# A change to a kernel

A Trainium2 kernel in raw Bass. Each change is traced through the code before it is run; then its result is given, and at the end why.

## The inputs

From the reference program:

~~~python
D_MODEL = 1024
BATCH = 1
SEQ = 256
DEPTH = 1
GRID_W = 64
CTX_LEN = 256
NH_M = 4
DQK_M = D_MODEL // 8
DV_M = D_MODEL // 4
MLSTM_CHUNK = 128
NH_D = 8
DH_D = D_MODEL // 16
Q_BLOCK = 128
ROPE_BASE = 10000.0
N_EXPERTS = 32
TOP_K = 4
D_FF = D_MODEL
SWIGLU_LIMIT = 7.0
SWIGLU_ALPHA = 1.702
EXPERT_BLOCK = 128
NORM_EPS = 1e-6
SPLIT_SIZES = (NH_M * DQK_M, NH_M * DQK_M, NH_M * DV_M, 4 * NH_M, NH_M * DV_M,
               NH_D * 2 * DH_D, NH_D * 2 * DH_D, NH_D * 2 * DH_D, D_MODEL, D_MODEL)
IN_COLS = sum(SPLIT_SIZES)
DEPTH_2 = 2
N_META = 16
BLOCK = 128
PAD = BLOCK - N_META
D_RNN = D_MODEL
LRU_BLOCKS = 8
LRU_BS = D_RNN // LRU_BLOCKS
LRU_C = 8.0
CONV_A = 4
N_Q_HEADS = 16
N_KV_HEADS = 2
HEAD_DIM = 64
Q_PER_KV = N_Q_HEADS // N_KV_HEADS
WINDOW = 128
Q_DIM = N_Q_HEADS * HEAD_DIM
KV_DIM = N_KV_HEADS * HEAD_DIM
EVEN_IN = 2 * D_RNN + Q_DIM + 2 * KV_DIM
EVEN_MIX = D_RNN + Q_DIM
D_SSM = 2 * D_MODEL
SSD_HEADDIM = 64
SSD_HEADS = D_SSM // SSD_HEADDIM
def setup_inputs(seed=0):
    out = dict(first_inputs(seed))
    for name, value in second_inputs(seed + 1).items():
        if name != "x":
            out[name + "_2"] = value
    return out
def setup_inputs(seed=0):
    import zlib
    import numpy as np
    out = dict(_drawn_inputs(seed))
    spreads = {}
    factors = {'mlstm_norm_g': 15.088,
     'diff_norm_g': 9.536,
     'router_b': 3.156,
     'exp_b1': 8.0,
     'exp_b2': 37.553,
     'l0_lru_b_a_2': 40.372,
     'l0_lru_b_x_2': 8.0,
     'l0_ffn_conv_b_2': 5.439,
     'l1_ssm_conv_b_2': 7.747,
     'l1_ffn_conv_b_2': 8.0,
     'norm2_g': 2.673}
    for name, (base, spread) in spreads.items():
        noise = np.random.default_rng([zlib.crc32(name.encode()), seed]).standard_normal(out[name].shape)
        drawn = base * np.exp(spread * noise) if base else spread * noise
        out[name] = jnp.asarray(drawn.astype(out[name].dtype))
    for name, factor in factors.items():
        out[name] = (out[name] * factor).astype(out[name].dtype)
    return out
~~~

## The kernel

This version passes the check below. Parts that the changes do not touch are left out, as marked.

~~~python
import math
from contextlib import ExitStack
import concourse.bass as bass
from concourse import mybir
import numpy as np
F32 = mybir.dt.float32
I32 = mybir.dt.int32
U32 = mybir.dt.uint32
ALU = mybir.AluOpType
ACT = mybir.ActivationFunctionType
AX_X = mybir.AxisListType.X
P = 128
# ... lines 13 to 18 left out
NH_D, DH_D = 8, 64
# ... lines 20 to 113 left out
CONST, NCONST = layout([
    ("ident", P), ("ones", P), ("eps", 1), ("eps2", 1), ("before", P), ("perm", P), ("mask", 2 * 512), ("cos", T), ("sin", T),
# ... lines 116 to 119 left out
def constants():
# ... lines 121 to 125 left out
    put("ident", p == j)
# ... lines 127 to 286 left out
        self.eng, self.sem, self.n = eng, sem, 0
# ... lines 288 to 293 left out
        self.eng, self.sem, self.i, self.per, self.n = eng, sem, i, per, 0
# ... lines 295 to 303 left out
def program(nc, dram, out):
    with ExitStack() as ctx:
# ... lines 306 to 308 left out
        def sem(name):
            if name not in sems:
                sems[name] = ctx.enter_context(nc.semaphore(name))
            return sems[name]
# ... lines 313 to 318 left out
        small = sb("small", [P, 512])
        bank = ctx.enter_context(nc.psum_tensor("bank", [P, 8, 512], F32))
# ... lines 321 to 342 left out
        ident, ones = cst("ident"), cst("ones")
# ... lines 344 to 556 left out
        def wide_sums(i):
            name, n = WIDE[i]
            if name in ("v", "dv"):
                return kd.rearrange("p a b -> p (a b)").rearrange("p (i q m) -> p i q m", i=4, q=KT // 2)
            room = {"dk": og.rearrange("p a b -> p (a b)"), "o": arena[:, rows:rows + 4 * KT // 2 * P]}
            room = room.get(name, kd.rearrange("p a b -> p (a b)")[:, 0:4 * KT // 2 * P])
# ... lines 563 to 610 left out
        def phase(eng, n):
            arrive(eng)
            eng.wait_ge(sem("phase"), 4 * n)
        def more_barrier(eng, n):
            eng.drain().then_inc(sem("more_phase"), 1)
            eng.wait_ge(sem("more_phase"), 3 * n)
        def gate_bank(n):
            alone = n < 10 or n in (12, 13)
            return bank[:, 7 if alone or n % 2 else 6, 0:T], alone
        lat = slice(0, T)
        ada = take(2, 512, at=KT * 2 * T)
        u = take(KT, 2 * T)
        qm = take(4, T)
        km = take(4, 2 * T)
        vm_at = Place.at
        vm = take(4, D)
        og = take(KT, T)
        qd = take(NH_D, T)
        kd = take(NH_D, 2 * T)
        vd = take(4, D)
        aout = take(KT, T)
        work = Place.at
        ctxT = qd
        sq = vd
        squares = sq.rearrange("p a (b c) -> p (a b) c", c=512)
        ulat = aout.rearrange("p a b -> p (a b)").rearrange("p (i q t) -> p i q t", i=4, q=KT // 2)
        bout = take(KT, T, at=vm_at)
        rs = small[:, :]
        tmp = small[:, :].rearrange("p (a b) -> p a b", a=2)
        crow = take(2, 2, T)
        rows = Place.at
        uall = arena[:, rows:rows + 4 * KT // 2 * T].rearrange("p (i q t) -> p i q t", i=4, q=KT // 2)
        Place.at += 2 * KT * T
        mrow = take(2, 2 * T)
        gates_at = work - KT * T - 4 * D
        grow = take(2, 2, 2 * T, at=gates_at)
        brow = take(2, 2 * T, at=gates_at + 2048)
        arow = take(2, 2 * T, at=gates_at + 3072)
        E2 = take(2, 4, T, at=rows)
        PM = take(2, 4, T, at=rows + 2048)
        emt = take(2, T, at=rows + 4096)
        dinv = take(T, at=rows + 4608)
        dabs = take(T, at=rows + 4864)
        cact = sb("cact", [P, 2 * KT, 16])
        ctmp = sb("ctmp", [P, 2 * KT])
        A1 = sb("A1", [P, 2, KT])
        A2 = sb("A2", [P, KT])
        rsc = sb("rsc", [P, TT])
        rconst = sb("rconst", [P, NE])
        fin_g = sb("fin_g", [P, KT])
        fin_w2 = sb("fin_w2", [P, KT])
        fin_w = sb("fin_w", [P, KT])
        fin_inv = sb("fin_inv", [P, KT])
        gtok = sb("gtok", [P, 4, 16])
        gt1 = sb("gt1", [P, 4, 16])
        gt2 = sb("gt2", [P, 4, 16])
        gt3 = sb("gt3", [P, 4, 16])
        acol = sb("acol", [P, 2, 4, 4])
        lamc = sb("lamc", [P, 8])
        dg = sb("dg", [P, KT])
        mx = sb("mx", [P, 4])
        nm = sb("nm", [P, 2, 4])
        den = sb("den", [P, 2, 4])
# ... lines 674 to 680 stand in the diff
        tmg = take(T, at=work + 512)
        y1 = qd
        xe = take(2, KT, CHUNK * GROUP, at=0)
        u2T = take(KT, T, at=0)
        sq2 = take(KT, T, at=2048)
        def turn_bank(t, b):
            return 2 * t + b
        b1r = take(2 * FF, at=2048)
        b2r = take(D, at=24576)
        ht = take(2, 512, at=4096)
        hg = take(2, 256, at=5120)
        hl = take(2, 256, at=5632)
        sgm = take(2, 256, at=6144)
        actT = take(2, KT, 2 * GROUP, at=6656)
        sel = take(2, TT, CHUNK * GROUP, at=7680)
        third = take(KT, GROUP, at=7680 + 512)
        assert chunk_due(0) is None and chunk_due(1) is None
        selg = take(2, TT, P, at=8704)
        u2tok = take(TT, D, at=13312)
        ys = take(2, D, at=23552)
        sgT = take(2, T, at=25600)
        b1P = take(2 * KT, NE, at=26112)
        Place.at = 30720
        actwarm = take(1)
        lg = take(TT, NE)
        top = take(TT, 8)
        topf = take(TT, 8)
        chosen = take(TT, 2 * NE)
        ntop = take(TT)
        gsum = take(TT)
        pg = take(TT, 2 * NE)
        gp = take(TT, 2 * NE)
        keys = take(NE)
        above = take(NE)
        key = take(1)
        total = take(1)
        rank = take(1)
        perm = take(2 * NE)
        over = take(NE)
        most_f = take(1)
        slots = take(GROUP * max(CAPACITY))
        assert Place.at <= ARENA
        rs2 = small[:, 0:T]
        pgT = small[:, T:2 * T]
        order_i = sb("order_i", [P, NE], I32)
        topi = sb("topi", [P, TT, 8], U32)
        most_i = sb("most_i", [P, 1], I32)
        Place.at = 0
        ub = take(KT, L)
        sqb = take(KT, L)
        ym_at = Place.at
        ym = take(KT, L)
        rsb = take(L)
        second = Place.at
        ga = take(KT, L)
        xr = take(KT, L + 3)
        MIX_ROOM = (second, Place.at)
        assert MIX_ROOM[0] + 4 * KT * (L // 2) <= MIX_ROOM[1] and MIX_ROOM[1] + 4 * KT * P <= Place.at + 2 * KT * L
        xc = take(KT, L)
        rg = take(KT, L)
        ig = take(KT, L)
        wlru = take(2, 8, P)
        q0 = take(KT, T)
# ... lines 744 to 778 left out
        diag = small[:, :].rearrange("p (h t) -> p h t", h=SH)
# ... lines 780 to 798 left out
        def wide_out(i):
# ... lines 800 to 804 left out
            dst = {"k": km, "o": og, "dq": qd, "dk": kd}[name][:, 2 * n:2 * n + 2, :]
# ... lines 806 to 867 left out
        def _(act):
# ... lines 869 to 901 left out
            copy_tiles(1, lambda n: qm[:, 2 + n, :], T)
            act.wait_ge(sem("gate_step"), 2)
            chain(act.activation(gt1[:, :, :], gtok[:, :, :], ACT.Abs))
            act.activation(gt1[:, :, :], gt1[:, :, :], ACT.Exp, scale=-1.0).then_inc(sem("gate_step"), 1)
            def wide_first(i):
                h = wide_width(i)
                act.wait_ge(sem("wide_done"), wide_done(i, "m2"))
                act.activation(wide_out(i)[0], wide_place(h)("m1").unsqueeze(1).to_broadcast([P, 2, h]), ACT.Copy)\
                   .then_inc(sem("seven_first"), 1)
            for i, (name, n) in enumerate(WIDE):
                if (name, n) == ("v", 0):
                    act.wait_ge(sem("gate_step"), 5)
                    for d in range(2):
                        for kind in range(2):
                            ins = act.activation(grow[0:4, d, kind, :], bank[0:4, 4 + 2 * d + kind, :], ACT.Copy)
                    ins.then_inc(sem("gate_step"), 1)
                if (name, n) == ("dv", 0):
                    act.wait_ge(sem("gate_step"), 8)
                    act.activation(acol[:, :, :, :], bank[:, 4, 0:32].rearrange("p (a b c) -> p a b c", a=2, b=4),
                                   ACT.Copy).then_inc(sem("gate_step"), 1)
                wide_first(i)
                if name == "o":
                    act.wait_ge(sem("wide_read"), 3 * i + 3)
                    act.activation(og[:, 2 * n:2 * n + 2, :], og[:, 2 * n:2 * n + 2, :], ACT.Sigmoid)
            at.unit += len(WIDE)
            def decay(i):
                act.wait_ge(sem("arg_ready"), i + 1)
                if i >= 2:
                    act.wait_ge(sem("m_fin"), i - 1)
                act.activation(E2[:, i % 2, :, :], E2[:, i % 2, :, :], ACT.Exp)
                act.activation(emt[:, i % 2, :], bank[:, 2 + i % 2, T:2 * T], ACT.Exp).then_inc(sem("decay_ready"), 1)
            def gate_copy(n):
                free = tile_out(act, at, n % 2 == 1)[1]
                act.activation(u[:, n, T:2 * T] if n < 8 else gb[:, n - 8, :], gate_bank(n)[0], ACT.Copy).then_inc(free, 1)
            decay(0)
            for i in range(8):
                if i < 7:
                    decay(i + 1)
                if i % 2 == 0:
                    at.unit += 2
                gate_copy(i)
                if i % 2 == 1:
                    at.unit += 2
                if i == 3:
                    act.wait_ge(sem("unit_used"), at.unit)
                    act.activation(ada[:, 0, :], bank[:, 6, :], ACT.Copy)\
                       .then_inc(sem("ada_copied"), 1)
                act.wait_ge(sem("m_sums"), i + 1)
                act.activation(dabs, bank[:, 5, 0:T], ACT.Abs).then_inc(sem("dabs_ready"), 1)
            phase(act, 1)
            act.activation(ada[:, 1, :], bank[:, 6, :], ACT.Copy).then_inc(sem("ada_copied"), 1)
            norm_squares(act, lambda k: aout[:, k, :], lambda k: sq8[:, k, :])
            act.wait_ge(sem("out_gated"), 1)
            gate_copy(8)
            act.wait_ge(sem("head_sums"), 1)
            act.activation(rs8[:, 0:4, :], bank[:, 0:2, :].rearrange("p a (b c) -> p (a b) c", c=T), ACT.Sqrt,
                           bias=cst("eps"), scale=1.0 / DV_M).then_inc(sem("head_root"), 1)
            act.wait_ge(sem("lambda_step"), 2)
            act.activation(lamc[:, 2:4], bank[:, 4, 0:2], ACT.Exp).then_inc(sem("lambda_step"), 1)
            gate_copy(9)
            gate_copy(10)
            phase(act, 2)
            gate_copy(11)
# ... lines 965 to 985 stand in the diff
            gate_copy(12)
            act.wait_ge(sem("head_sums"), 2)
            act.activation(rs8[:, :, :], bank[:, 0:4, :].rearrange("p a (b c) -> p (a b) c", c=T), ACT.Sqrt,
                           bias=cst("eps"), scale=1.0 / (2 * DH_D)).then_inc(sem("head_root"), 1)
            for n in range(13, 16):
                gate_copy(n)
            phase(act, 4)
            act.wait_ge(sem("bank_read0"), at.out // NL)
            act.wait_ge(sem("bank_read1"), at.out // NL)
            for n in range(8):
                act.activation(u[:, n, T:2 * T], u[:, n, T:2 * T], ACT.Sigmoid).then_inc(sem("gate_sig"), 1)
                act.activation(gb[:, n, :], gb[:, n, :], ACT.Sigmoid).then_inc(sem("gate_sig"), 1)
            for n in range(16):
                tile_skip(at, n % 2 == 1)
            def sqrt_table():
                act.activation(lamc[:, 6:7], cst("eps"), ACT.Sqrt)
            act.activation(fin_w[:, :], fin_w2[:, :], ACT.Sqrt)
            act.wait_ge(sem("merged"), 1)
            for k in range(KT):
                tile_taken(act, at, k % 2 == 1)
                act.activation(sq2[:, k, :], xT[:, k, :], ACT.Square)
                act.activation(u2T[:, k, :], xT[:, k, :], ACT.Copy, scale=A2[:, k:k + 1]).then_inc(sem("squares"), 1)
            at.norm += 1
            act.wait_ge(sem("norm_sum"), at.norm)
            act.activation(rsc[:, :], bank[:, NB_NORM, 0:TT], ACT.Sqrt, bias=cst("eps"), scale=1.0 / D)\
               .then_inc(sem("norm_root"), 1)
            act.activation(lamc[:, 7:8], cst("eps"), ACT.Exp)
            act.wait_ge(sem("u2_turned"), 1)
            for t in range(TT):
                for b in range(2):
                    act.activation(u2tok[:, t, b * 512:(b + 1) * 512], bank[:, turn_bank(t, b), :], ACT.Copy)\
                       .then_inc(sem("u2tok_ready"), 1)
            for t in range(TT):
                act.wait_ge(sem("top_negated"), t + 1)
                act.activation(pg[:, t, 0:NE], lg[:, t, :], ACT.Exp, bias=ntop[:, t:t + 1])\
                   .then_inc(sem("gate_exps"), 1)
            for i, (ka, kb) in enumerate(LEAD_PARTS):
                act.wait_ge(sem("gathered"), i + 1)
                for k in range(ka, kb):
                    ins = act.activation(xe[:, 0, k, 0:LEAD], bank[:, i, (k - ka) * LEAD:(k - ka + 1) * LEAD], ACT.Identity,
                                         bias=mod[:, 24 + k, 0:1])
                ins.then_inc(sem("xe_ready"), 1)
            act.wait_ge(sem("route_step"), 6)
            act.activation(pgT[0:2 * NE, :], bank[0:2 * NE, 6, 0:T], ACT.Copy).then_inc(sem("pgT_ready"), 1)
            def gathered(c, b, at_bank):
                act.wait_ge(sem("gathered"), NLEAD + 4 * c + b + 1)
                if c >= 2:
                    act.wait_ge(sem("w1_group"), CHUNK * (c - 1))
                lead = LEAD if c == 0 else 0
                for k in (2 * b, 2 * b + 1):
                    ins = act.activation(xe[:, c % 2, k, lead:], bank[:, at_bank, (k % 2) * 256 + lead:(k % 2 + 1) * 256],
                                         ACT.Identity, bias=mod[:, 24 + k, 0:1])
                ins.then_inc(sem("xe_ready"), 1)
            def gates_turned(q):
                act.wait_ge(sem("sg_turned"), q + 1)
                if q >= 2:
                    act.wait_ge(sem("quad_added"), q - 1)
                act.activation(sgT[:, q % 2, :], bank[:, 6 if q == QUADS - 1 else 7, 0:T], ACT.Copy)\
                   .then_inc(sem("sgT_ready"), 1)
            def results(n):
                act.wait_ge(sem("w2_item"), n + 1)
                for i, g in enumerate(ITEMS[n][1]):
                    if g // QUAD >= 2:
# ... lines 1049 to 1364 left out
        def _(dve):
            at = Count()
            chain = Chain(dve, sem("dve_chain"))
# ... lines 1368 to 1426 left out
            def rotation(n):
                x = qd[:, n, :] if n < NH_D else kd[:, n - NH_D, lat]
# ... lines 1429 to 1474 left out
            for i, (name, n) in enumerate(WIDE):
# ... lines 1476 to 1487 left out
                if name == "dk" and n >= 1 or (name, n) == ("o", 0):
                    heads = NH_D + 2 * (i - WIDE_AT["dk", 1])
                    rotation(heads)
                    rotation(heads + 1)
            def decay_args(i):
                h, d = i // 2, i % 2
                dve.wait_ge(sem("m_rows"), i + 1)
                for c in range(4):
                    ins = dve.tensor_scalar(E2[:, i % 2, c, :], bank[:, 2 + i % 2, 0:T], acol[:, d, c, h:h + 1], 0.0,
                                            ALU.add, ALU.min)
                ins.then_inc(sem("arg_ready"), 1)
            def weights(i):
                dve.wait_ge(sem("decay_ready"), i + 1)
                mask = cst("mask", (i % 2) * 512, 512).rearrange("p (a b) -> p a b", a=2)
                chain(dve.tensor_tensor(E2[:, i % 2, 0:2, :], E2[:, i % 2, 0:2, :], mask, ALU.mult))
                if i >= 2:
                    dve.wait_ge(sem("m_sums"), i - 1)
                for b in range(2):
                    ins = dve.scalar_tensor_tensor(
                        out=PM[:, i % 2, 2 * b:2 * b + 2, :], in0=bank[:, b, :].rearrange("p (a b) -> p a b", a=2),
                        scalar=P ** -0.5, in1=E2[:, i % 2, 2 * b:2 * b + 2, :], op0=ALU.mult, op1=ALU.mult)
                ins.then_inc(sem("m_weights"), 1)
            def divide(i):
                h, d = i // 2, i % 2
                dve.wait_ge(sem("dabs_ready"), i + 1)
                chain(dve.tensor_tensor(dinv, dabs, emt[:, i % 2, :], ALU.max))
                chain(dve.reciprocal(dinv, dinv))
                for j in range(2):
                    dst = aout[:, 2 * h + j, :] if d == 0 else tmp[:, j, :]
                    ins = dve.tensor_tensor(dst, bank[:, 4, j * T:(j + 1) * T], dinv, ALU.mult)
                ins.then_inc(sem("m_fin"), 1)
                dve.wait_ge(sem("m_fin"), i + 1)
                if d == 1:
                    chain(dve.tensor_tensor(aout[:, 2 * h:2 * h + 2, :], aout[:, 2 * h:2 * h + 2, :], tmp, ALU.add))
            dve.wait_ge(sem("gate_step"), 9)
            decay_args(0)
            for i in range(8):
                if i < 7:
                    decay_args(i + 1)
                weights(i)
                if i > 0:
                    divide(i - 1)
            divide(7)
            phase(dve, 1)
            for j in range(2):
                ins = dve.tensor_tensor(lamc[:, j:j + 1], prm("lam_p", 2 * j), prm("lam_p", 2 * j + 1), ALU.mult)
            ins.then_inc(sem("lambda_step"), 1)
            dve.wait_ge(sem("squares"), 2 * KT)
            dve.tensor_tensor(aout[:, :, :], aout[:, :, :], og[:, :, :], ALU.mult).then_inc(sem("out_gated"), 1)
            dve.wait_ge(sem("out_gated"), 1)
            modulation(1, 2)
            modulation(2, 3)
            chain(dve.scalar_tensor_tensor(out=A2[:, :], in0=mod[:, 32:40, 0], scalar=1.0,
                                           in1=prm("norm2_g", 0, 8), op0=ALU.add, op1=ALU.mult))
            chain(dve.tensor_tensor(fin_g[:, :], prm("final_g", 0, 8), prm("l0_pre", 0, 8), ALU.mult))
            chain(dve.tensor_tensor(fin_w2[:, :], prm("final_g", 0, 8), prm("final_g", 0, 8), ALU.mult))
            chain(dve.tensor_scalar(fin_w2[:, :], fin_w2[:, :], EPS, None, ALU.add))
            chain(dve.reciprocal(fin_inv[:, :], fin_w2[:, :]))
            dve.wait_ge(sem("head_root"), 1)
            chain(dve.reciprocal(rs8[:, 0:4, :], rs8[:, 0:4, :]))
            for k in range(KT):
                ins = dve.scalar_tensor_tensor(out=aout[:, k, :], in0=aout[:, k, :], scalar=prm("mnorm_g", k),
                                               in1=rs8[:, k // 2, :], op0=ALU.mult, op1=ALU.mult)
            chain(ins)
            phase(dve, 2)
# ... lines 1553 to 1577 stand in the diff
                chain(dve.reciprocal(rs8[:, k, :], rs8[:, k, :]))
                dve.scalar_tensor_tensor(out=bout[:, k, :], in0=bout[:, k, :], scalar=dg[:, k:k + 1],
                                         in1=rs8[:, k, :], op0=ALU.mult, op1=ALU.mult).then_inc(sem("bout_normed"), 1)
            phase(dve, 4)
            at.unit, at.tile, at.out = MERGE0
            for p in range(4):
                for branch in range(2):
                    for c in range(2):
                        n = 2 * p + c
                        dve.wait_ge(sem("gate_sig"), 2 * n + branch + 1)
                        o, free = tile_out(dve, at, c == 1)
                        y = y1[:, n, :]
                        if branch == 0:
                            dve.tensor_tensor(y, o[:, 0:T], u[:, n, T:2 * T], ALU.mult).then_inc(free, 1)
                        else:
                            dve.tensor_tensor(tmg, o[:, 0:T], gb[:, n, :], ALU.mult).then_inc(free, 1)
                            dve.wait_ge(free, (at.out + 1) // NL)
                            chain(dve.tensor_tensor(y, y, tmg, ALU.add))
            dve.wait_ge(sem("route_const"), 1)
            chain(dve.tensor_tensor(rconst[:, :], bank[:, 4, 0:NE], prm("router_b", 0, NE), ALU.add))
            dve.drain().then_inc(sem("merged"), 1)
            for k in range(8):
                o, free = tile_out(dve, at, k % 2 == 1)
                dve.scalar_tensor_tensor(out=xT[:, k, :], in0=o[:, 0:T], scalar=mod[:, 16 + k, 0:1], in1=xT[:, k, :],
                                         op0=ALU.mult, op1=ALU.add).then_inc(free, 1)
            norm_inverse(dve, at, chain, rsc[:, :])
            dve.wait_ge(sem("route_step"), 1)
            for t in range(TT):
                chain(dve.scalar_tensor_tensor(out=lg[:, t, :], in0=bank[:, 4, t * NE:(t + 1) * NE], scalar=rsc[:, t:t + 1],
                                               in1=rconst[:, :], op0=ALU.mult, op1=ALU.add))
                chain(dve.max(top[:, t, :], lg[:, t, :]))
                chain(dve.max_index(topi[:, t, :], top[:, t, :], lg[:, t, :]))
                chain(dve.tensor_copy(topf[:, t, :], topi[:, t, :]))
                dve.tensor_scalar(ntop[:, t:t + 1], top[:, t, 0:1], -1.0, None, ALU.mult).then_inc(sem("top_negated"), 1)
                chain(dve.tensor_scalar(chosen[:, t, :], cst("iota"), topf[:, t, 0:1], None, ALU.is_equal))
                for j in range(1, TOPK):
                    ins = dve.scalar_tensor_tensor(out=chosen[:, t, :], in0=cst("iota"), scalar=topf[:, t, j:j + 1],
                                                   in1=chosen[:, t, :], op0=ALU.is_equal, op1=ALU.add)
                    if j < TOPK - 1:
                        chain(ins)
                ins.then_inc(sem("chosen_ready"), 1)
            dve.wait_ge(sem("chosen_ready"), TT)
            dve.wait_ge(sem("route_step"), 2)
            for t in range(TT):
                chain(dve.scalar_tensor_tensor(out=pg[:, t, NE:2 * NE], in0=bank[:, 5, t * NE:(t + 1) * NE], scalar=1.0,
                                               in1=chosen[:, t, 0:NE], op0=ALU.add, op1=ALU.mult))
                chain(dve.tensor_scalar(pg[:, t, NE:2 * NE], pg[:, t, NE:2 * NE], -1.0, None, ALU.add))
            for t in range(TT):
                ins = dve.tensor_scalar(sel[:, 0, t, 0:LEAD], cst("slot")[:, 0:LEAD], pg[:, t, NE:NE + 1], rsc[:, t:t + 1],
                                        ALU.is_equal, ALU.mult)
            ins.then_inc(sem("sel_ready"), 1)
            dve.wait_ge(sem("route_step"), 3)
            chain(dve.tensor_copy(total[0:2 * NE, :], bank[0:2 * NE, 7, 0:1]))
            chain(dve.scalar_tensor_tensor(out=keys[0:2 * NE, :], in0=bank[0:2 * NE, 4, 2 * NE:3 * NE], scalar=float(NE),
                                           in1=cst("tie")[0:2 * NE, :], op0=ALU.mult, op1=ALU.add))
            chain(dve.scalar_tensor_tensor(out=key[0:2 * NE, :], in0=total[0:2 * NE, :], scalar=float(NE),
                                           in1=cst("tie_col")[0:2 * NE, :], op0=ALU.mult, op1=ALU.add))
            chain(dve.tensor_scalar(above[0:2 * NE, :], keys[0:2 * NE, :], key[0:2 * NE, :], None, ALU.is_gt))
            chain(dve.reduce_sum(rank[0:2 * NE, :], above[0:2 * NE, :], AX_X))
            chain(dve.tensor_tensor(rank[0:2 * NE, :], rank[0:2 * NE, :], cst("half")[0:2 * NE, :], ALU.add))
            dve.tensor_scalar(perm[0:2 * NE, :], cst("ranks")[0:2 * NE, :], rank[0:2 * NE, :], None, ALU.is_equal)\
               .then_inc(sem("route_step"), 1)
            dve.wait_ge(sem("route_step"), 5)
            dve.tensor_copy(order_i[0:1, :], bank[0:1, 7, NE:2 * NE]).then_inc(sem("route_known"), 1)
# ... lines 1642 to 2032 left out
            dve.tensor_tensor(diag[0:SH, :, :], csr[0:SH, T:L].unsqueeze(1).to_broadcast([SH, SH, META]),
                              ident[0:SH, 0:SH].unsqueeze(2).to_broadcast([SH, SH, META]), ALU.mult)\
# ... lines 2035 to 2156 left out
        def _(pe):
# ... lines 2158 to 2166 left out
            def ada_turn(row, b):
                for c in range(4):
                    mm = pe.transpose(bank[:, b, c * P:(c + 1) * P], row(c), ident)
# ... lines 2170 to 2243 left out
            def rotate(n):
                x = qd[:, n, :] if n < NH_D else kd[:, n - NH_D, lat]
                pe.wait_ge(sem("wide_read"), 3 * WIDE_AT[("dq" if n < NH_D else "dk"), n % NH_D // 2] + 3)
# ... lines 2247 to 2254 left out
            for i, (name, n) in enumerate(WIDE):
                if (name, n) == ("v", 0):
# ... lines 2257 to 2259 left out
                    for d in range(2):
                        for kind in range(2):
                            for t in range(4):
                                c = 8 * d + 4 * kind
                                mm = pe.transpose(bank[0:4, 4 + 2 * d + kind, t * P:(t + 1) * P], gtok[:, t, c:c + 4], ident)
                    mm.then_inc(sem("gate_step"), 1)
                if (name, n) == ("dv", 0):
                    pe.wait_ge(sem("gate_step"), 7)
                    for d in range(2):
                        for c in range(4):
                            mm = pe.transpose(bank[:, 4, (4 * d + c) * 4:(4 * d + c) * 4 + 4],
                                              arow[0:4, d, c * P:(c + 1) * P], cst("ident")[0:4, 0:4])
# ... lines 2272 to 2275 left out
                if name == "dk" and n >= 1 or (name, n) == ("o", 0):
                    middle = lambda n=NH_D + 2 * (i - WIDE_AT["dk", 1]): rotate_pair(n)
# ... lines 2278 to 2283 left out
            def m_rows(i):
                h, d = i // 2, i % 2
                if i >= 2:
                    pe.wait_ge(sem("decay_ready"), i - 1)
                pe.matmul(bank[:, 2 + i % 2, :], cst("ident", h, 1).to_broadcast([P, P]), crow[:, d, :, :],
                          start=True, stop=True).then_inc(sem("m_rows"), 1)
            def gate_tile(n):
                s = slot_filled(pe, at)
                o, alone = gate_bank(n)
                last = at.out - 1 if alone else at.out - 2
                pe.wait_ge(sem(f"bank_read{last % NL}"), last // NL + 1)
                at.out += 1
                for k in range(KT):
                    mm = pe.matmul(o, ring[:, s, k * 256 + n % 2 * P:k * 256 + (n % 2 + 1) * P], u_lat(k),
                                   start=(k == 0), stop=(k == KT - 1))
                mm.then_inc(sem("tile_done") if n % 2 == 0 else sem("unit_used"), 1)
                at.unit += n % 2
            m_rows(0)
            pe.wait_ge(sem("wide_read"), 3 * len(WIDE) - 1)
            m_scores(0)
            pe.wait_ge(sem("wide_read"), 3 * len(WIDE))
            pe.wait_ge(sem("rot_read"), 2 * NH_D)
            for i in range(8):
                h = i // 2
                if i < 7:
                    m_rows(i + 1)
                if i % 2 == 1:
                    gate_tile(i)
                if i == 4:
                    pe.wait_ge(sem("ada_copied"), 3)
                for n in (2 * i, 2 * i + 1):
                    ada_unit(n % KT, 6)
                if i % 2 == 0:
                    gate_tile(i)
                pe.wait_ge(sem("m_weights"), i + 1)
                if i % 2 == 1 and h < 3:
                    m_scores(h + 1)
                if i >= 1:
                    pe.wait_ge(sem("m_fin"), i)
                for j in range(2):
                    for c in range(4):
                        pe.matmul(bank[:, 4, j * T:(j + 1) * T], vm[:, c, h * DV_M + j * P:h * DV_M + (j + 1) * P],
                                  PM[:, i % 2, c, :], start=(c == 0), stop=(c == 3))
                for c in range(4):
                    mm = pe.matmul(bank[:, 5, 0:T], ones, PM[:, i % 2, c, :], start=(c == 0), stop=(c == 3))
                mm.then_inc(sem("m_sums"), 1)
            arrive(pe)
            gate_tile(8)
            pe.wait_ge(sem("phase"), 4)
            for k in range(KT):
                pe.wait_ge(sem("squares"), at.norm + k + 1)
                h = k // 2
                mm = pe.matmul(bank[:, h // 2, (h % 2) * T:(h % 2 + 1) * T], ones, sq8[:, k, :],
                               start=(k % 2 == 0), stop=(k % 2 == 1))
            at.norm += KT
            mm.then_inc(sem("head_sums"), 1)
            pe.wait_ge(sem("ada_copied"), 4)
            ada_turn(lambda c: ada[:, 0, c * P:(c + 1) * P], 2)
            ada_turn(lambda c: ada[:, 1, c * P:(c + 1) * P], 3)
            pe.wait_ge(sem("lambda_step"), 1)
            pe.matmul(bank[:, 4, 0:2], ones, lamc[:, 0:2], start=True, stop=True).then_inc(sem("lambda_step"), 1)
            arrive(pe)
            for n in range(9, 12):
# ... lines 2347 to 2371 stand in the diff
                for c in range(4):
# ... lines 2373 to 2378 stand in the diff
            for k in range(KT):
                pe.wait_ge(sem("squares"), at.norm + k + 1)
                mm = pe.matmul(bank[:, k // 2, (k % 2) * T:(k % 2 + 1) * T], ones, sq8[:, k, :], start=True, stop=True)
            at.norm += KT
            mm.then_inc(sem("head_sums"), 1)
            arrive(pe)
            for n in range(13, 16):
                gate_tile(n)
            for k in range(KT):
                mm = pe.matmul(bank[:, 4, 0:NE], mod[:, 24 + k, 0:1].to_broadcast([P, P]), wr[:, k, :],
                               start=(k == 0), stop=(k == KT - 1))
            mm.then_inc(sem("route_const"), 1)
            for p in range(4):
                project(pe, at, 1, lambda k: aout[:, k, :], T)
                project(pe, at, 1, lambda k: bout[:, k, :], T, first=lambda k: pe.wait_ge(sem("bout_normed"), k + 1))
            pe.wait_ge(sem("merged"), 1)
            def x_routed(k):
                pe.wait_ge(sem("squares"), at.norm + k + 1)
                for t in range(TT):
                    mm = pe.matmul(bank[:, NB_NORM, t:t + 1], sq2[:, k, t * P:(t + 1) * P], ones[:, 0:1],
                                   start=(k == 0 and t == 0), stop=(k == KT - 1), skip_group_check=True)
                if k == KT - 1:
                    mm.then_inc(sem("norm_sum"), 1)
                for t in range(TT):
                    mm = pe.matmul(bank[:, 4, t * NE:(t + 1) * NE], u2T[:, k, t * P:(t + 1) * P], wr[:, k, :],
                                   start=(k == 0 and t == 0), stop=(k == KT - 1), skip_group_check=True)
                if k == KT - 1:
                    mm.then_inc(sem("route_step"), 1)
                for t in range(TT):
                    mm = pe.transpose(bank[:, turn_bank(t, k // 4), (k % 4) * P:(k % 4 + 1) * P], u2T[:, k, t * P:(t + 1) * P], ident)
                if k == KT - 1:
                    mm.then_inc(sem("u2_turned"), 1)
            project(pe, at, 4, lambda k: y1[:, k, :], T, behind=lambda c: x_routed(c - 1) if c >= 1 else None)
            x_routed(KT - 1)
            at.norm += KT
            pe.wait_ge(sem("chosen_ready"), 2)
            pe.wait_ge(sem("norm_root"), 2)
            pe.matmul(bank[:, 5, 0:NE], cst("before"), chosen[:, 0, 0:NE], start=True, stop=True)
            pe.matmul(bank[:, 5, NE:2 * NE], cst("before"), chosen[:, 1, 0:NE], start=True, stop=False)
            pe.matmul(bank[:, 5, NE:2 * NE], ones, chosen[:, 0, 0:NE], start=False, stop=True)\
              .then_inc(sem("route_step"), 1)
            for t in range(TT):
                pe.matmul(bank[0:2 * NE, 7, 0:1], chosen[:, t, :], ones[:, 0:1], start=(t == 0), stop=(t == TT - 1))
            for t in range(TT):
                mm = pe.matmul(bank[:, 4, 2 * NE:3 * NE], ones, chosen[:, t, 0:NE], start=(t == 0), stop=(t == TT - 1))
            mm.then_inc(sem("route_step"), 1)
            def lead_gather(i):
                ka, kb = LEAD_PARTS[i]
                for k in range(ka, kb):
                    for t in range(TT):
                        mm = pe.matmul(bank[:, i, (k - ka) * LEAD:(k - ka + 1) * LEAD], u2tok[:, t, k * P:(k + 1) * P],
                                       sel[:, 0, t, 0:LEAD], start=(t == 0), stop=(t == TT - 1))
                mm.then_inc(sem("gathered"), 1)
            def order_row():
                pe.wait_ge(sem("route_step"), 4)
                pe.matmul(bank[0:1, 7, NE:2 * NE], cst("expert")[0:NE, :], perm[0:NE, 0:NE], start=True, stop=True)
                pe.matmul(bank[0:1, 7, 2 * NE:3 * NE], total[0:NE, :], perm[0:NE, 0:NE], start=True, stop=True)\
                  .then_inc(sem("route_step"), 1)
            def turn_routes():
                pe.wait_ge(sem("gate_ready"), TT)
                for t in range(TT):
                    mm = pe.transpose(bank[0:2 * NE, 6, t * P:(t + 1) * P], pg[:, t, :], ident)
                mm.then_inc(sem("route_step"), 1)
# ... lines 2442 to 2469 left out
            def turn_gates(q):
                pe.wait_ge(sem("selg_ready"), q + 1)
                for t in range(TT):
                    mm = pe.transpose(bank[:, 6 if q == QUADS - 1 else 7, t * P:(t + 1) * P], selg[:, q % 2, t, :], ident)
# ... lines 2474 to 2484 left out
            def turn_hidden(g):
# ... lines 2486 to 2488 left out
                for c in range(4):
                    mm = pe.transpose(bank[:, 6, c * P:(c + 1) * P], ht[:, g % 2, c * P:(c + 1) * P], ident)
# ... lines 2491 to 2607 left out
            with pe.If(most > 0):
                more_barrier(pe, 1)
                with pe.Fori(0, MORE) as b:
                    with pe.Fori(0, NE) as r:
# ... lines 2612 to 2622 left out
                        for t in range(TT):
                            mm = pe.transpose(bank[0:2 * GROUP, 6, t * P:(t + 1) * P], selg[:, 0, t, 0:2 * GROUP], ident)
# ... lines 2625 to 2634 left out
                        for g in range(2):
                            pe.wait_ge(sem("ht_ready"), i * 2 + (GROUPS + g + 1))
                            for c in range(4):
                                mm = pe.transpose(bank[:, 6 + g, c * P:(c + 1) * P], ht[:, g, c * P:(c + 1) * P], ident)
# ... lines 2639 to 2769 left out
            def swa_turn(i):
# ... lines 2771 to 2774 left out
                if i < HEADS2:
                    for c in range(3):
                        mm = pe.transpose(bank[:, 3 + i % 2, c * P:(c + 1) * P], p[:, c * P:(c + 1) * P], ident)
                else:
                    for c, (s0, m) in enumerate(TOK):
                        mm = pe.transpose(bank[0:m, 3 + i % 2, c * P:(c + 1) * P], p[:, s0:s0 + m], ident)
# ... lines 2781 to 2819 left out
            pe.matmul(bank[64:64 + SH, 4, 0:L], ident[0:SH, 0:SH], csr[0:SH, :], start=True, stop=True)
            pe.matmul(bank[0:META, 3, :], ones[0:SH, 0:META], diag[0:SH, :, :], start=True, stop=True).then_inc(sem("dt_step"), 1)
            for c, (t0, n) in enumerate(TOK):
                pe.transpose(bank[0:n, 2, c * 64:c * 64 + SH], csr[0:SH, t0:t0 + n], ident[0:SH, 0:SH])
                mm = pe.transpose(bank[0:n, 2, c * 64 + SH:c * 64 + 2 * SH], dtr[0:SH, t0:t0 + n], ident[0:SH, 0:SH])
            mm.then_inc(sem("dt_step"), 1)
            def turn_x(i):
# ... lines 2827 to 2831 left out
                for c in range(4):
                    mm = pe.transpose(bank[0:n, i % 2, c * P:(c + 1) * P], xb[:, 4 * cb + c, t0:t0 + n], ident)
# ... lines 2834 to 2857 left out
            def ssm_row_pair(heads):
                for h in heads:
                    ssm_ready(h)
                for c, (t0, n) in enumerate(TOK[0:2]):
                    for h in heads:
                        half = slice(64 * (h % 2), 64 * (h % 2) + 64)
                        mm = pe.matmul(bank[:, ROW_BANKS[h % 4], SEG[c]:SEG[c] + L - t0],
                                       cst("ident", 64 * (h % 2) + h, 1)[half, :].to_broadcast([64, P]), csr[half, t0:L],
# ... lines 2866 to 2895 left out
            def spread(g):
                rows = slice(32 * (g % 4), 32 * (g % 4) + 32)
                pe.matmul(bank[:, g % 6, LATE:L], cst("ident", 32 * (g % 4) + g, 1)[rows, :].to_broadcast([32, P]), rs8g[rows, LATE:],
# ... lines 2899 to 2917 left out
        chain(dve.scalar_tensor_tensor(out=q, in0=q, scalar=1.0 / n, in1=e, op0=ALU.add, op1=ALU.mult))
    chain(dve.scalar_tensor_tensor(out=q, in0=q, scalar=1.0, in1=s, op0=ALU.add, op1=ALU.mult))
# ... lines 2920 to 2932 left out
~~~

## The check

Each version is built for the chip and then run in the instruction-level simulator with its race detector on. The run must end, and the outputs must be finite and agree with the reference within bounds. A version can fail by a data race, a semaphore race, a deadlock, NaN or inf, wrong values, a read of memory that it has not written, or a refusal by the build. The simulator fills memory that was never written with NaN and refuses most reads of bytes that still belong to an earlier tile. The race detector takes semaphore waits and drains, with what follows from them, as order. Queue order serves between TensorE's matmuls and transposes, except in the row-tile case below; on another engine it does not order a compute instruction's write after an earlier compute instruction's read, whatever the distance. It also counts as data races, when nothing orders them, two engines on one PSUM bank and 32-partition quadrant, reads included; two matmuls from different row tiles of one tiling mode into one bank and quadrant; and two Pool instructions in which different Q7 cores both read or both write the same 16 partitions, the cores being counted from each operand's start partition. A wait on an engine's compute instruction covers its earlier compute instructions. Most reads of SBUF or PSUM bytes last written under another tensor's name are refused, padding included.

## Change 1, to the kernel above

~~~diff
--- before.py
+++ after.py
@@ -674,7 +674,6 @@
         rden = sb("rden", [P, 4])
         PA = take(2, 4, 512, at=work)
         aT = take(4, T, at=work + 4096)
-        inverse = small[:, :].rearrange("p (a b c) -> p a b c", a=2, b=2)
         rs8 = take(KT, T, at=work)
         sq8 = take(KT, T, at=work + 2048)
         gb = og
@@ -965,21 +964,24 @@
             def head_out(h):
                 act.wait_ge(sem("d_out"), h + 1)
                 act.activation(bout[:, h, :], bank[:, 6, 0:T], ACT.Copy).then_inc(sem("bout_ready"), 1)
-            for h in range(NH_D):
+            def turned_copy(h, qt):
+                act.wait_ge(sem("a_turned"), 2 * h + qt + 1)
+                act.activation(aT[:, :, qt * P:(qt + 1) * P],
+                               bank[:, 4 + qt, :].rearrange("p (a b) -> p a b", a=4), ACT.Copy)\
+                   .then_inc(sem("aT_ready"), 1)
+            for h in range(NH_D + 2):
                 if h >= 2:
+                    turned_copy(h - 2, 1)
+                if 2 <= h < NH_D:
                     act.wait_ge(sem("a_turned"), 2 * (h - 1))
-                for j in range(4):
+                for j in range(4 if h < NH_D else 0):
                     act.wait_ge(sem("negmax"), 4 * h + j + 1)
                     act.activation(PA[:, h % 2, j, :], bank[:, j, :], ACT.Exp, bias=nm[:, h % 2, j:j + 1],
                                    scale=DH_D ** -0.5, accum_out=den[:, h % 2, j:j + 1]).then_inc(sem("probs"), 1)
-                if h >= 1:
-                    head_out(h - 1)
-                for qt in range(2):
-                    act.wait_ge(sem("a_turned"), 2 * h + qt + 1)
-                    act.activation(aT[:, :, qt * P:(qt + 1) * P],
-                                   bank[:, 4 + qt, :].rearrange("p (a b) -> p a b", a=4), ACT.Copy)\
-                       .then_inc(sem("aT_ready"), 1)
-            head_out(NH_D - 1)
+                if h >= 2:
+                    head_out(h - 2)
+                if 1 <= h <= NH_D:
+                    turned_copy(h - 1, 0)
             phase(act, 3)
             act.wait_ge(sem("bout_ready"), NH_D)
             norm_squares(act, lambda k: bout[:, k, :], lambda k: sq8[:, k, :])
@@ -1553,25 +1555,29 @@
             dve.wait_ge(sem("lambda_step"), 3)
             chain(dve.tensor_tensor(lamc[:, 4:5], lamc[:, 3:4], lamc[:, 2:3], ALU.subtract))
             chain(dve.tensor_scalar(lamc[:, 5:6], lamc[:, 4:5], -LAM_INIT, None, ALU.add))
-            for h in range(NH_D):
+            def maxima(h):
                 for qt in range(2):
                     maps = slice(2 * qt, 2 * qt + 2)
                     dve.wait_ge(sem("scores"), 4 * h + 2 * qt + 2)
                     chain(dve.reduce_max(mx[:, maps], bank[:, maps, :], AX_X))
                     dve.tensor_scalar(nm[:, h % 2, maps], mx[:, maps], -DH_D ** -0.5, None, ALU.mult)\
                        .then_inc(sem("negmax"), 2)
+            def difference(h):
                 dve.wait_ge(sem("probs"), 4 * h + 4)
+                if h >= 1:
+                    dve.wait_ge(sem("a_ready"), 2 * h)
                 chain(dve.reciprocal(rden[:, :], den[:, h % 2, :]))
-                chain(dve.scalar_tensor_tensor(out=rden[:, 1:4:2], in0=rden[:, 1:4:2], scalar=lamc[:, 5:6],
-                                               in1=den[:, h % 2, 0:4:2], op0=ALU.mult, op1=ALU.mult))
-                if h >= 2:
-                    dve.wait_ge(sem("a_turned"), 2 * (h - 1))
+                chain(dve.tensor_scalar(rden[:, 1:4:2], rden[:, 1:4:2], lamc[:, 5:6], None, ALU.mult))
                 for qt in range(2):
-                    dve.tensor_scalar(inverse[:, h % 2, qt, :], ident, rden[:, 2 * qt:2 * qt + 1], None, ALU.mult)\
-                       .then_inc(sem("a_ready"), 1)
+                    chain(dve.tensor_scalar(PA[:, h % 2, 2 * qt, :], PA[:, h % 2, 2 * qt, :], rden[:, 2 * qt:2 * qt + 1], None, ALU.mult))
                     dve.scalar_tensor_tensor(out=PA[:, h % 2, 2 * qt, :], in0=PA[:, h % 2, 2 * qt + 1, :],
                                              scalar=rden[:, 2 * qt + 1:2 * qt + 2], in1=PA[:, h % 2, 2 * qt, :],
                                              op0=ALU.mult, op1=ALU.add).then_inc(sem("a_ready"), 1)
+            for h in range(NH_D + 1):
+                if h < NH_D:
+                    maxima(h)
+                if h >= 1:
+                    difference(h - 1)
             phase(dve, 3)
             dve.wait_ge(sem("head_root"), 2)
             for k in range(KT):
@@ -2347,25 +2353,20 @@
                 gate_tile(n)
             pe.wait_ge(sem("phase"), 4 * 2)
             pe.wait_ge(sem("lambda_step"), 3)
-            def d_scores(h):
-                for qt in range(2):
-                    if h >= 1:
-                        pe.wait_ge(sem("probs"), 4 * h + 2 * qt - 2)
-                    for m in range(2):
-                        pe.matmul(bank[:, 2 * qt + m, :], qd[64 * m:64 * m + 64, h, qt * P:(qt + 1) * P],
-                                  kd[64 * m:64 * m + 64, h, :], start=True, stop=True).then_inc(sem("scores"), 1)
-            d_scores(0)
-            for h in range(NH_D):
-                if h < NH_D - 1:
-                    d_scores(h + 1)
-                for qt in range(2):
-                    pe.wait_ge(sem("a_ready"), 4 * h + 2 * qt + 2)
-                    if h >= 1:
-                        pe.wait_ge(sem("aT_ready"), 2 * h + qt - 1)
-                    for c in range(4):
-                        mm = pe.matmul(bank[:, 4 + qt, c * P:(c + 1) * P], PA[:, h % 2, 2 * qt, c * P:(c + 1) * P],
-                                       inverse[:, h % 2, qt, :], start=True, stop=True)
-                    mm.then_inc(sem("a_turned"), 1)
+            def d_scores(h, qt):
+                if h >= 1:
+                    pe.wait_ge(sem("probs"), 4 * h + 2 * qt - 2)
+                for m in range(2):
+                    pe.matmul(bank[:, 2 * qt + m, :], qd[64 * m:64 * m + 64, h, qt * P:(qt + 1) * P],
+                              kd[64 * m:64 * m + 64, h, :], start=True, stop=True).then_inc(sem("scores"), 1)
+            def d_turn(h, qt):
+                pe.wait_ge(sem("a_ready"), 2 * h + qt + 1)
+                if h >= 1:
+                    pe.wait_ge(sem("aT_ready"), 2 * h + qt - 1)
+                for c in range(4):
+                    mm = pe.transpose(bank[:, 4 + qt, c * P:(c + 1) * P], PA[:, h % 2, 2 * qt, c * P:(c + 1) * P], ident)
+                mm.then_inc(sem("a_turned"), 1)
+            def d_values(h):
                 pe.wait_ge(sem("aT_ready"), 2 * h + 2)
                 if h >= 1:
                     pe.wait_ge(sem("bout_ready"), h)
@@ -2373,6 +2374,16 @@
                     mm = pe.matmul(bank[:, 6, 0:T], vd[:, c, h * P:(h + 1) * P], aT[:, c, :],
                                    start=(c == 0), stop=(c == 3))
                 mm.then_inc(sem("d_out"), 1)
+            d_scores(0, 0)
+            d_scores(0, 1)
+            for h in range(NH_D + 2):
+                if h >= 2:
+                    d_values(h - 2)
+                for qt in range(2):
+                    if h + 1 < NH_D:
+                        d_scores(h + 1, qt)
+                    if 1 <= h <= NH_D:
+                        d_turn(h - 1, qt)
             arrive(pe)
             gate_tile(12)
             pe.wait_ge(sem("phase"), 4 * 3)
~~~

### Trace

1. The hunks, in order.
 - Declarations: `inverse`, a view of `small`, is removed. `PA`, `aT`, `rs8` and `sq8` keep their places.
 - ScalarE: the head loop becomes ten trips. It touches `PA`, `den`, `aT`, `bout`, banks 0-6, and `negmax`, `probs`, `a_turned`, `aT_ready`, `d_out`, `bout_ready`.
 - VectorE: the loop splits into `maxima(h)` and `difference(h)`, the latter one head behind. `a_ready` falls from 4 to 2 increments a head, and normalisation is now done in `PA`.
 - TensorE: `d_scores` takes a `qt`, the scaled matmul becomes `pe.transpose` with `ident`, and `d_values` runs two trips behind.
 - TensorE: the new ten-trip driver.

2. Arithmetic. The old form gave P0 plus P1·(λ'·den0/den1), then multiplied by 1/den0 through `inverse`. The new form is `rden = 1/den`, with odd columns times `lamc[:, 5:6]`. Then PA[2qt] *= 1/den0, and PA[2qt] = PA[2qt+1]·(λ'/den1) + PA[2qt]. The two are equal. `ident` transposes the [P,128] chunks into bank 4+qt in fp32, as the matmul against a diagonal did. Chunk c goes to columns c*P, and the `a=4` rearrangement still matches.

3. Legality. `tensor_scalar(rden[:, 1:4:2], ..., lamc[:, 5:6], None, ALU.mult)` is SBUF to SBUF with a pointer scalar. The `scalar_tensor_tensor` takes two SBUF inputs that both start at partition 0, so the Trainium skill's quadrant hazard on VectorE does not arise. In-place operands coincide exactly, so the two-port hazard of partial overlap is absent. The transpose reads SBUF and writes fp32 PSUM within one 2 KiB bank.

4. Can the three engines lock? First trips:
 - TensorE: scores(0,0), (0,1) give `scores`=4. VectorE maxima(0) gives `negmax`=4, and ScalarE exps give `probs`=4.
 - TensorE h=0: scores(1,0) needs `probs` 2 and scores(1,1) needs 4; both are met, so `scores`=8. VectorE maxima(1) gives `negmax`=8, and difference(0) needs `probs` 4 and gives `a_ready`=2.
 - ScalarE h=1: four exps give `probs`=8, then copy(0,0) waits for `a_turned` 1.
 - TensorE h=1: scores(2,0) needs `probs` 6, turn(0,0) needs `a_ready` 1, scores(2,1) needs `probs` 8, turn(0,1) needs `a_ready` 2. None of them needs a later ScalarE step.
 - ScalarE h=2: copy(0,1) needs `a_turned` 2, giving `aT_ready`=2. The exps of head 2 need `negmax` 10 and 12 from maxima(2), which needs `scores` 12, already issued.
 - TensorE h=2: values(0) needs `aT_ready` 2, scores(3,0) needs `probs` 10, turn(1,0) needs `a_ready` 3 and `aT_ready` 1, scores(3,1) needs `probs` 12, turn(1,1) needs `a_ready` 4 and `aT_ready` 2.
 - ScalarE head_out(0) needs `d_out` 1, and copy(1,0) needs `a_turned` 3. All can be met.

5. A middle trip, h=5. TensorE values(3) needs `aT_ready` 8, from ScalarE copy(3,1) at the start of its h=5, which needs `a_turned` 8 from TensorE h=4. It also needs `bout_ready` 3, from head_out(2) at ScalarE h=4. Then scores(6,0) needs `probs` 22, from the head-5 exps, which precede head_out(3). There is no cycle.

6. The last trips.
 - TensorE h=7: values(5), turn(6,0), turn(6,1) with `a_ready` 14. VectorE reaches difference(6) after maxima(7), whose `scores` 32 was issued at TensorE h=6.
 - TensorE h=8: values(6) needs `aT_ready` 14 from copy(6,1), the first act of ScalarE h=8, and `bout_ready` 6 from ScalarE h=7. Then turn(7,0) and turn(7,1) need `a_ready` 15 and 16 and `aT_ready` 13 and 14.
 - ScalarE h=8: no exps, head_out(6), copy(7,0). h=9: copy(7,1), head_out(7).
 - TensorE h=9: values(7) needs `aT_ready` 16 and `bout_ready` 7. Everything drains, with `bout_ready` 8 as the line after `phase(act, 3)` expects.

7. Is `aT` single-buffered too thinly? copy(1,0) overwrites the first query half that values(0) reads. On ScalarE, `head_out(h - 2)` waits `d_out` ≥ h-1 and comes before `turned_copy(h - 1, 0)`. At h=2 this is `d_out` 1, the completion of values(0). The second half, copy(1,1), is later still. Conversely values(h) waits `aT_ready` 2h+2, which counts both halves because the copies run (0,0), (0,1), (1,0) in order. The question closes on `act.wait_ge(sem("d_out"), h + 1)`.

8. Double-buffered `PA` and `den`. The exps of head 2 overwrite slot 0, with `a_turned` ≥ 2 waited first. That is turn(0,1), which waited for `a_ready` 2, the last VectorE instruction of difference(0). So TensorE's reads and VectorE's reads and writes of `PA`, and the chained `reciprocal` read of `den`, are finished. The general h uses 2(h-1), that is, head h-2 complete.

9. `nm` and `mx`. maxima(2) writes `nm[:, 0, 0:2]` after `scores` 10. Those matmuls waited for `probs` 6, later than head 0's last exp at 4, so the bias reads are over. maxima(1) rewriting `mx[:, 0:2]` follows `scores` 6, whose matmuls waited for `probs` 2, which waited for `negmax` 2, the increment of the earlier reader of `mx`. The qt=1 pair closes the same way with `probs` 4.

10. `rden` has one buffer and queue order does not cover a write after a read on VectorE. difference(1) waits `a_ready` 2 before `reciprocal`, which is both fused instructions of difference(0). For head h it is 2h, exactly the increments of heads 0 to h-1. Inside a head the scaling into `PA[.., 2*qt, :]` is chained before its fused reader. The qt=1 scaling after the unchained qt=0 fusion touches disjoint columns. An off-by-one is absent.

11. PSUM. Do two engines share a bank?
 - Banks 0-3: scores(h+1,qt) wait `probs` 4h+2qt+2, the exps of both banks; those waited `negmax`, so VectorE is done too. ScalarE reads bank j only after the `negmax` of its pair.
 - Banks 4/5: turn(h,qt) waits `aT_ready` 2h+qt-1. For (1,0) that is 1, copy(0,0); for (1,1) it is 2, copy(0,1). The first turns follow `lambda_step` 3, so ScalarE's read of bank 4 is past.
 - Bank 6: values(h) waits `bout_ready` h; the earlier gate tile 10 there is copied before `phase(act, 2)`.
 - The 64-row tiles m=0 and m=1 always write banks of different parity, so different row tiles do not meet in one bank.

12. Semaphore races. `a_ready` is raised by VectorE only, `aT_ready` and `probs` by ScalarE only, `a_turned`, `d_out` and `scores` by TensorE only. Thresholds match completion of in-order work on one engine. Of these, all totals except that of `a_ready` are unchanged; whether an omitted line uses `a_ready` or `inverse` cannot be told.

13. After the loop `sq8` and `rs8` overlay `PA`. ScalarE writes `sq8` after `phase(act, 3)`; TensorE's `arrive(pe)` follows values(7) and VectorE's `phase(dve, 3)` follows difference(7). The overlay is ordered.

14. No fault was found in data, order, banks or counts. The riskiest access is copy(h-1,0) into the single `aT` while TensorE runs a head behind; `head_out(h - 2)` placed before it closes that. The forecast is a pass, with the residue in omitted users of `a_ready`.

Verdict before the run: it passes the check (chance of passing: 91 in 100).

### Result

The version passed the check. It also gave the right result on a Trainium2 chip.

## Why change 1 passed

A near version failed with a data race:

~~~text
RaceCondition: Single-core race (core 0)
WRITE(rden) without proper synchronization with prior op READ(rden) which is DVE instruction #505, but this WRITE is only synchronized with DVE instructions through #504.
[cut]
~~~

From that version to this one:

~~~diff
--- before.py
+++ after.py
@@ -1565,4 +1565,6 @@
             def difference(h):
                 dve.wait_ge(sem("probs"), 4 * h + 4)
+                if h >= 1:
+                    dve.wait_ge(sem("a_ready"), 2 * h)
                 chain(dve.reciprocal(rden[:, :], den[:, h % 2, :]))
                 chain(dve.tensor_scalar(rden[:, 1:4:2], rden[:, 1:4:2], lamc[:, 5:6], None, ALU.mult))
~~~

The easiest place to break is `rden`, one buffer shared by all heads. `difference(h)` ends with an unchained `scalar_tensor_tensor` that reads `rden[:, 2 * qt + 1:2 * qt + 2]`, and the next `difference` begins by overwriting all of `rden` with `reciprocal`. The deciding rule is the check's: outside TensorE, queue order does not order a compute instruction's write after an earlier compute instruction's read.

The added `dve.wait_ge(sem("a_ready"), 2 * h)` waits for the last fused reader of head h-1. The near version lacks only those lines. Its message says that the write of `rden` is ordered through #504 while the read is #505. The likely pair is the last fused read of one head (#505), just after the chained scaling (#504), and the next head's `reciprocal`.

The likely place is the last trip. For earlier heads, `maxima(h)` lies between two differences, and its `chain(dve.reduce_max(...))` would cover the fused read, if `chain` waits as its use suggests (its body is left out). At `h = 8` in the driver no `maxima` runs, so `difference(7)` directly follows `difference(6)`; the new wait is then for 14. The `probs` wait for 32 does not help, since head 7's exps require only `a_turned` 12, head 5. The old loop ran the chained maxima in every trip, between each head's uses of `rden`.

The trace in hindsight. Step 10 decided it: it names `rden` as the single buffer, notes that queue order does not serve on VectorE, and counts the wait as 2h. Its worked case, `difference(1)`, is one where the maxima of head 2 probably order the pair already; the bare case is `difference(7)`, covered by its general count.

Step 14 named the `aT` copy as riskiest, while the near run broke at `rden`. Step 13 rests on the bodies of `arrive` and `phase`, partly left out, and step 12 leaves omitted users of `a_ready` and `inverse` open; the pass settles those doubts for the check, and the correct chip result for that run.

To carry over. When a VectorE loop is split and skewed by one head, check each single buffer in the trip where one half no longer runs, because chained instructions of that half may have been the only thing ordering the next write after the last read.
